# A change to a kernel

A Trainium2 kernel in raw Bass. Each change is traced through the code before it is run; then its result is given, and at the end why.

## The inputs

From the reference program:

~~~python
D_MODEL = 1024
BATCH = 1
SEQ = 256
DEPTH = 1
PLE_DIM = 256
MIX_WIDTH = D_MODEL
HG_WIDTH = D_MODEL // 2
HG_HEADS = 4
HG_DK = HG_WIDTH // HG_HEADS
HG_DV = HG_WIDTH // HG_HEADS
HG_CHUNK = 64
SB_WIDTH = MIX_WIDTH - HG_WIDTH
SB_HEADS = 8
SB_DH = SB_WIDTH // SB_HEADS
SB_BLOCK = 128
D_FF = -(-8 * D_MODEL // (3 * 256)) * 256
IN_COLS = 4 * HG_WIDTH + 3 * SB_WIDTH
EPS = 1e-6
D_MIX = D_MODEL
D_LRU = D_MIX // 2
LRU_HEADS = 8
LRU_HEAD_DIM = D_LRU // LRU_HEADS
CONV_WIDTH = 4
LRU_C = 8.0
D_GLA = D_MIX - D_LRU
GLA_HEADS = 4
GLA_DV = D_GLA // GLA_HEADS
GLA_DK = GLA_DV // 2
GLA_GATE_RANK = 16
GLA_GATE_NORM = 16.0
GLA_CHUNK = 64
N_GROUPS = 4
EXPERTS_PER_GROUP = 8
N_EXPERTS = N_GROUPS * EXPERTS_PER_GROUP
TOP_K = 2
D_EXPERT = D_MODEL // 2
MOE_BLOCK = 256
D_IN_PROJ = 2 * D_LRU + 2 * GLA_HEADS * GLA_DK + 2 * D_GLA + GLA_GATE_RANK
_drawn_inputs = setup_inputs
def setup_inputs(seed=0):
    out = dict(first_inputs(seed))
    for name, value in second_inputs(seed + 1).items():
        if name != "x":
            out[name + "_2"] = value
    return out
def setup_inputs(seed=0):
    import zlib
    import numpy as np
    out = dict(_drawn_inputs(seed))
    spreads = {}
    factors = {'conv_b_2': 3.393,
     'lru_br_2': 23.312,
     'lru_bi_2': 7.56,
     'gla_ba_2': 8.0,
     'b_coarse_2': 28.581,
     'b_fine_2': 8.0}
    for name, (base, spread) in spreads.items():
        noise = np.random.default_rng([zlib.crc32(name.encode()), seed]).standard_normal(out[name].shape)
        drawn = base * np.exp(spread * noise) if base else spread * noise
        out[name] = __import__('jax').numpy.asarray(drawn.astype(out[name].dtype))
    for name, factor in factors.items():
        out[name] = (out[name] * factor).astype(out[name].dtype)
    return out
~~~

## The kernel

This version passes the check below. Parts that the changes do not touch are left out, as marked.

~~~python
from contextlib import ExitStack
import concourse.bass as bass
from concourse import mybir
F32 = mybir.dt.float32
F32R = mybir.dt.float32r
I32 = mybir.dt.int32
U32 = mybir.dt.uint32
ALU = mybir.AluOpType
ACT = mybir.ActivationFunctionType
AX = mybir.AxisListType
P = 128
EPS = 1e-6
# ... lines 13 to 15 left out
def build_program(nc, d, out):
    T, D = d["x"].shape[1:]
    KT = D // P
    TT = T // P
    D_FF = d["w_down"].shape[1]
    IN1 = d["w_in"].shape[2]
# ... lines 22 to 24 left out
    HT = HW // P
# ... lines 26 to 28 left out
    SCALE_SB = float(SB_DH) ** -0.5
# ... lines 30 to 43 left out
    CH = 2048
    assert (T, D, DE, NE) == (256, 1024, 512, 32) and HW == 512
    ctx = ExitStack()
    with ctx:
# ... lines 48 to 59 stand in the diff
                       (("wout1", D // 512), ("pgate", D // 512), ("wout2", D // 512))):
            group, rounds = layers[0][0], 0
            for layer, n in layers:
                for j in range(2):
                    shared[f"{layer}_full{j}"] = (f"{group}_slot{j}_full", 16 * rounds)
                    shared[f"{layer}_hi{j}"] = (f"{group}_slot{j}_hi", 2 * rounds)
                    shared[f"{layer}_lo{j}"] = (f"{group}_slot{j}_lo", 2 * rounds)
# ... lines 67 to 73 stand in the diff
                "dve": ["hid_ready", "yt_out0", "yt_out1", "byt_out0", "byt_out1"],
                "pe": ["down_done", "gu_free0", "gu_free1", "d_free0", "d_free1"]}
        for names in FREE.values():
            for name in names:
# ... lines 78 to 84 stand in the diff
                ("act_b", (("lam", 3), ("glr_out", 1), ("gv_out", 2), ("ga", 5), ("ge_ready", 4),
                           ("lgate_out", 8), ("lru_a", 1), ("lru_th", 1), ("gelu_tanh", 1),
# ... lines 87 to 93 stand in the diff
                ("dve_b", (("gs_ready", 2), ("lam_v", 3), ("conv", 16), ("ls_ready", 1),
                           ("b64_ready", 8), ("b256_ready", 2), ("la_ready", 4), ("gi_ready", 1),
                           ("gelu_a", 2), ("gelu_in", 1), ("a2_ready", 1), ("lru_m", 1),
                           ("gelu_y", 1), ("u_ready", 1), ("lru_h", 4), ("og_rinv", 2),
                           ("og_normed", 2), ("x2_ready", 8), ("cs_ready", 1), ("a_set", 1),
                           ("dm_ready", 1), ("h2lo", 4), ("tbl_ready", 2), ("psel_ready", 2), ("pw_ready", 2),
# ... lines 100 to 106 stand in the diff
                          ("gl_done", 6), ("og_done", 2), ("og_ss", 2), ("lgt_done", 1), ("lg_done", 1),
                          ("tok_done", 4), ("rank_done", 1), ("xtok_done", 4), ("xs_done", 8), ("pwt_done", 2),
                          ("pw_done", 1), ("yt_done", 8), ("comb_done", 4)))):
            done = 0
            for name, n in steps:
                shared[name] = (f"{engine}_steps", done)
                done += n
        sems = {}
        def sem(name):
            name, _ = shared.get(name, (name, 0))
            if name not in sems:
                sems[name] = ctx.enter_context(nc.semaphore(name))
            return sems[name]
# ... lines 120 to 125 left out
        slot = [Wlo[:, i * CH:(i + 1) * CH] for i in range(6)]
# ... lines 127 to 129 left out
        projR = sb("projR", [P, (IN1 // P) * T])
        R24, R24_r = with_float32r("R24", [P, 3 * KT * T])
        hT = sb("hT", [P, KT * T])
        mixin = sb("mixin", [P, KT * T])
# ... lines 134 to 140 left out
        uT = R24[:, 0:KT * T]
# ... lines 142 to 147 left out
        ident = sb("ident", [P, P])
        ones = sb("ones", [P, T])
# ... lines 150 to 156 left out
        epsc = sb("epsc", [P, 1])
        vrow = sb("vrow", [P, P])
        brow = sb("brow", [P, P])
# ... lines 160 to 163 left out
        VROWS = [("attn_pre_norm", KT), ("hg_lower_gamma", 2 * HT), ("hg_out_norm", HT),
# ... lines 165 to 172 left out
        NV = at
        def v(name, k=0):
            return vec[:, VO[name] + k:VO[name] + k + 1]
        bank = [ctx.enter_context(nc.psum_tensor(f"bank{i}", [P, 512], F32)) for i in range(8)]
        def tile(region, k, n=1):
            return region[:, k * T:(k + n) * T]
# ... lines 179 to 188 left out
        crep = sb("crep", [P, KT * 36])
        csil = sb("csil", [P, KT])
        cnow = crep[:, KT * 32:KT * 36]
        def upto(name, value=1):
            _, before = shared.get(name, (name, 0))
            return sem(name), value + before
        def signal_free(e, engine):
# ... lines 196 to 202 stand in the diff
        wout2 = ("wout2", d["w_out_2"][0], D // 256, (2, 3), (6, 7, 8, 9), (2, 3), SRC_LO)
        IN2_FULL = IN2 // 256 * 256
        HALF = CH // 2
        def sp_load(sp, layer, i, j):
            name, w, _, sl = layer[:4]
            sp.dma_start(slot[sl[j]].rearrange("p (k n) -> p k n", k=KT),
                         w.rearrange("(k p) n -> p k n", p=P)[:, :, bass.ds(i * 512 + j * 256, 256)]
                         ).then_inc(sem(f"{name}_full{j}"), 16)
        def sp_dense(sp, layer):
            name, n = layer[0], layer[2]
            for j in range(2):
                sp_load(sp, layer, 0, j)
# ... lines 215 to 218 left out
        def act_hi(act, layer, i, j):
            name, sl, parts = layer[0], layer[3], layer[4]
            act.wait_ge(*upto(f"{name}_full{j}", i * 16 + 16))
            for h in range(2):
                c = slice(h * HALF, (h + 1) * HALF)
                act.activation(slot_r[parts[2 * j]][:, c], slot[sl[j]][:, c], ACT.Copy
                               ).then_inc(sem(f"{name}_hi{j}"), 1)
        def dve_lo(dve, layer, i, j):
            name, sl, parts = layer[0], layer[3], layer[4]
            for h in range(2):
                c = slice(h * HALF, (h + 1) * HALF)
                dve.wait_ge(*upto(f"{name}_hi{j}", i * 2 + (h + 1)))
                dve.tensor_tensor(slot_r[parts[2 * j + 1]][:, c], slot[sl[j]][:, c],
                                  slot_r[parts[2 * j]][:, c].bitcast(F32), ALU.subtract
                                  ).then_inc(sem(f"{name}_lo{j}"), 1)
        def act_first(act, layer):
            for j in range(2):
                act_hi(act, layer, 0, j)
        def dve_first(dve, layer):
            for j in range(2):
                dve_lo(dve, layer, 0, j)
        def act_dense(act, layer, dst, func=ACT.Copy):
            name, n, bk = layer[0], layer[2], layer[5]
            def copy_out(i, j):
                act.activation(dst[:, bass.ds(i * 1024 + j * 512, 512)], bank[bk[j]][:, :], func
                               ).then_inc(sem(f"{name}_out{j}"), 1)
            with act.Fori(1, n // 2) as i:
                for j in range(2):
                    act.wait_ge(*upto(f"{name}_done{j}", i))
                    act_hi(act, layer, i, j)
                    copy_out(i - 1, j)
            for j in range(2):
                act.wait_ge(*upto(f"{name}_done{j}", n // 2))
                copy_out(n // 2 - 1, j)
        def dve_dense(dve, layer):
            with dve.Fori(1, layer[2] // 2) as i:
                for j in range(2):
                    dve_lo(dve, layer, i, j)
        def act_source(act, name, src, at, ready):
            for b in range(4):
                ready(b)
                act.activation(tile(R24_r[:, at[0]:at[0] + KT * T], 2 * b, 2), tile(src, 2 * b, 2),
                               ACT.Copy).then_inc(sem(f"{name}_src_hi"), 1)
        def dve_source(dve, name, src, at):
            for b in range(4):
                dve.wait_ge(*upto(f"{name}_src_hi", b + 1))
                dve.tensor_tensor(tile(R24_r[:, at[1]:at[1] + KT * T], 2 * b, 2),
                                  tile(src, 2 * b, 2),
                                  tile(R24_r[:, at[0]:at[0] + KT * T], 2 * b, 2).bitcast(F32),
                                  ALU.subtract).then_inc(sem(f"{name}_src_lo"), 1)
        def pe_chunk(pe, b, parts, at, name):
            w_hi, w_lo = slot_r[parts[0]], slot_r[parts[1]]
            x_hi, x_lo = (R24_r[:, a:a + KT * T] for a in at)
            for t in range(2):
                for k in range(KT):
                    c = slice(k * 256 + t * P, k * 256 + (t + 1) * P)
                    o = b[:, t * T:(t + 1) * T]
                    pe.matmul(o, w_hi[:, c], tile(x_hi, k), start=(k == 0), stop=False)
                    pe.matmul(o, w_hi[:, c], tile(x_lo, k), start=False, stop=False)
                    mm = pe.matmul(o, w_lo[:, c], tile(x_hi, k), start=False, stop=(k == KT - 1))
            mm.then_inc(sem(name), 1)
# ... lines 280 to 287 left out
        def rms_of(name):
            return rms[:, T:2 * T] if name == "nsb" else rms[:, 0:T]
        def act_norm(act, name, src, n, width, ready, layer=None):
            for b in range(n // 2):
                ready(b)
                act.activation(tile(sq, 2 * b, 2), tile(src, 2 * b, 2), ACT.Square
                               ).then_inc(sem(f"{name}_sq"), 1)
            if layer:
                act_first(act, layer)
            act.activation(small[:, 63:64], epsc[:, :], ACT.Sqrt).then_inc(sem("root_table"), 1)
            act.wait_ge(*upto(f"{name}_ss"))
            act.activation(rms_of(name), bank[7][:, 0:T], ACT.Sqrt, bias=epsc[:, :],
                           scale=1.0 / width).then_inc(sem(f"{name}_rms"), 1)
        def pe_norm(pe, name, n):
            for k in range(n):
                if k % 2 == 0:
                    pe.wait_ge(*upto(f"{name}_sq", k // 2 + 1))
                mm = pe.matmul(bank[7][:, 0:T], ones[:, 0:P], tile(sq, k),
                               start=(k == 0), stop=(k == n - 1))
            mm.then_inc(sem(f"{name}_ss"), 1)
        def dve_norm(dve, name, src, gain, dst, n):
            dve.wait_ge(*upto(f"{name}_rms"))
            dve.reciprocal(rms_of(name), rms_of(name)).then_inc(sem(f"{name}_rinv"), 1)
            dve.wait_ge(*upto(f"{name}_rinv"))
            for k in range(n):
                dve.scalar_tensor_tensor(out=tile(dst, k), in0=tile(src, k), scalar=gain(k),
                                         in1=rms_of(name), op0=ALU.mult, op1=ALU.mult
                                         ).then_inc(sem(f"{name}_out"), 1)
# ... lines 316 to 361 left out
        ed = [uT[:, 0:1024], uT[:, 1024:2048]]
# ... lines 363 to 367 left out
        def mod_row(b):
            return mixin[:, b * 512:(b + 1) * 512]
        block = ctx.enter_context(nc.Block())
        ffn_g = d["w_gate_up"][0].rearrange("(k p) n -> p k n", p=P)
        ffn_d = d["w_down"][0].rearrange("(k p) n -> p k n", p=P)
# ... lines 373 to 407 stand in the diff
            def ffn_load(i, first):
                if not first:
                    sp.wait_ge(*upto("gate_lo", i))
                sp.dma_start(slot[0].rearrange("p (k n) -> p k n", k=KT),
                             ffn_g[:, :, bass.ds(i * 256, 256)]).then_inc(sem("gate_full"), 16)
                if not first:
                    sp.wait_ge(*upto("up_lo", i))
                sp.dma_start(slot[1].rearrange("p (k n) -> p k n", k=KT),
                             ffn_g[:, :, bass.ds(i * 256 + D_FF, 256)]).then_inc(sem("up_full"), 16)
                if not first:
                    sp.wait_ge(*upto("down_lo", i))
                sp.dma_start(slot[4].rearrange("p (k n) -> p k n", k=2),
                             ffn_d[:, bass.ds(i * 2, 2), :]).then_inc(sem("down_full"), 16)
            ffn_load(0, True)
            with sp.Fori(1, NF) as i:
                ffn_load(i, False)
            sp.dma_start(slot[5].rearrange("p (k n) -> p k n", k=PLE // P),
# ... lines 425 to 427 left out
            sp.wait_ge(*upto("wout1_lo1", 4))
# ... lines 429 to 436 stand in the diff
                for r in range(2):
# ... lines 438 to 491 left out
        def _(pool):
            pool.memset(ones[:, :], 1.0).then_inc(sem("ones_set"), 1)
            pool.memset(ident[:, :], 0.0).then_inc(sem("c0"), 1)
            pool.memset(tri_ge[:, :], 1.0).then_inc(sem("c0"), 1)
            pool.memset(tri_lt[:, :], 1.0).then_inc(sem("c0"), 1)
            pool.memset(epsc[:, :], EPS).then_inc(sem("c0"), 1)
            pool.memset(negm[:, :], -1.0).then_inc(sem("c0"), 1)
            pool.memset(bigm[:, :], 0.0).then_inc(sem("c0"), 1)
            pool.memset(lmask[:, :, :], 0.0).then_inc(sem("c0"), 1)
            pool.wait_ge(*upto("c0", 7))
# ... lines 502 to 536 left out
                               pattern=[[-GLA_CHUNK, P // GLA_CHUNK], [0, GLA_CHUNK]],
                               channel_multiplier=1).then_inc(sem("c1"), 1)
# ... lines 539 to 549 stand in the diff
                pool.memset(z, 0.0).then_inc(sem("lv_zero"), 1)
            pool.wait_ge(*upto("q_ready"))
            pool.memset(S4[:, :], 0.0).then_inc(sem("lv_zero"), 1)
# ... lines 553 to 559 stand in the diff
                      allow_small_or_imprecise_dtypes=True).then_inc(sem("iotas"), 1)
            pool.iota(iotc[:, :], pattern=[[0, TT], [1, NG]], base=0, channel_multiplier=0,
# ... lines 562 to 582 left out
            for name, part, tiles in (("h1_ready", "npost_out", 2), ("h2_ready", "nfpost_out", 2),
                                      ("h3_ready", "ple_ready", 1)):
                for b in range(4):
                    pool.wait_ge(*upto(part, tiles * (b + 1)))
# ... lines 587 to 627 left out
        def _(act):
            signal_free(act, "act")
            act.dma_start(x_tok.rearrange("p (t n) -> p t n", t=TT),
                          d["x"][0].rearrange("(t p) n -> p t n", p=P)).then_inc(sem("x_in"), 16)
            for name, n in VROWS[1::2]:
                act.dma_start(vrow[VO[name]:VO[name] + n, :], vector_rows(name)
                              ).then_inc(sem("v_in"), 16)
            act.dma_start(brow[0:6 * KT, :], d["b_ada_2"].rearrange("a (k p) -> (a k) p", p=P)
# ... lines 636 to 662 stand in the diff
            act.activation(S4[:, :], tile(projR, 0, 4), ACT.Sigmoid).then_inc(sem("hg_sig"), 1)
            act.wait_ge(*upto("f_ready", 4))
            act.activation(tile(projR, 4, 4), tile(projR, 4, 4), ACT.Sigmoid, scale=-1.0
                           ).then_inc(sem("hg_sig"), 1)
            act.activation(G4[:, :], tile(projR, 12, 4), ACT.Sigmoid).then_inc(sem("hg_sig"), 1)
            act.activation(T4[:, :], T4[:, :], ACT.Ln).then_inc(sem("g_ready"), 1)
            for n, dst in enumerate((V4, SV4)):
                for t in range(TT):
                    act.wait_ge(*upto("vtok_done", n * TT + t + 1))
                    act.activation(dst[:, t * HW:(t + 1) * HW], bank[2 + t][:, :], ACT.Copy
                                   ).then_inc(sem("vtok_ready"), 1)
            for h in range(SB_HEADS):
                act.wait_ge(*upto("z_done", h + 1))
                act.activation(zb[:, h * 384:(h + 1) * 384], bank[h % 4][:, 0:384], ACT.Copy,
                               scale=SCALE_SB).then_inc(sem("z_out"), 1)
            for li in range(len(ALL_LEVELS)):
# ... lines 679 to 682 left out
                    act.activation(lb_, zb, ACT.Abs).then_inc(sem("sp"), 1)
                elif li == 2:
                    act.wait_ge(*upto("sp", 1))
                    act.activation(lb_, lb_, ACT.Exp, scale=-1.0).then_inc(sem("sp"), 1)
# ... lines 687 to 697 stand in the diff
                act.activation(zb[:, h * 384:(h + 1) * 384], zb[:, h * 384:(h + 1) * 384], ACT.Exp
                               ).then_inc(sem("a_ready"), 1)
            for b in range(2):
                act.wait_ge(*upto("ohg_done", b + 1))
                act.activation(tile(mixin, 2 * b, 2), bank[b][:, :], ACT.Copy
                               ).then_inc(sem("ohg_out"), 1)
            act_norm(act, "nhg", mixin, HT, HW, lambda b: act.wait_ge(*upto("ohg_out", b + 1)))
            for b in range(2):
                act.wait_ge(*upto("osb_done", b + 1))
                act.activation(tile(mixin, HT + 2 * b, 2), bank[2 + b][:, :], ACT.Copy
# ... lines 708 to 722 left out
            act.activation(slot_r[6], slot[0], ACT.Copy).then_inc(sem("gate_hi"), 1)
            act.wait_ge(*upto("up_full", 16))
            act.activation(slot_r[8], slot[1], ACT.Copy).then_inc(sem("up_hi"), 1)
            act_norm(act, "nffn", hT, KT, D, lambda b: act.wait_ge(*upto("h1_ready", b + 1)))
            act.wait_ge(*upto("wout1_out1", 2))
            act_source(act, "ffn", uT, SRC_HI, lambda b: act.wait_ge(*upto("nffn_out", 2 * b + 2)))
            def ffn_parts(i, last):
# ... lines 730 to 732 left out
                if not last:
                    act.wait_ge(*upto("gate_full", i * 16 + 32))
                    act.activation(slot_r[6], slot[0], ACT.Copy).then_inc(sem("gate_hi"), 1)
                act.wait_ge(*upto("down_full", i * 16 + 16))
                act.wait_ge(*upto("down_done", i))
                act.activation(slot_r[10], slot[4], ACT.Copy).then_inc(sem("down_hi"), 1)
                act.wait_ge(*upto("hid_ready", i + 1))
                act.activation(T4_r[:, 0:512], S4[:, 512:1024], ACT.Copy).then_inc(sem("hid_hi"), 1)
                if not last:
                    act.wait_ge(*upto("up_full", i * 16 + 32))
                    act.wait_ge(*upto("up_done", i + 1))
                    act.activation(slot_r[8], slot[1], ACT.Copy).then_inc(sem("up_hi"), 1)
# ... lines 745 to 751 left out
            act_norm(act, "nfpost", mixT, KT, D, lambda b: act.wait_ge(*upto("y_out", b + 1)),
# ... lines 753 to 757 left out
            act_source(act, "pgate", hT, SRC_LO, lambda b: act.wait_ge(*upto("h2_ready", b + 1)))
            act.wait_ge(*upto("vec_ready", 2))
# ... lines 760 to 762 left out
            act.activation(lru[:, 0:HT], lru[:, 0:HT], ACT.Exp, scale=-1.0).then_inc(sem("lam"), 1)
            act.wait_ge(*upto("lam", 2))
            act.activation(lru[:, 0:HT], lru[:, 0:HT], ACT.Ln, bias=1.0).then_inc(sem("lam"), 1)
            act_dense(act, pgate, mixT, ACT.Sigmoid)
            def shift(name, mod_tile):
                for k in range(KT):
                    act.wait_ge(*upto(f"{name}_out", k + 1))
                    act.activation(tile(uT, k), tile(uT, k), ACT.Identity,
                                   bias=modT[:, mod_tile + k:mod_tile + k + 1]
                                   ).then_inc(sem(f"{name}_shift"), 1)
            act_first(act, proj2)
            act_norm(act, "nmix2", hT, KT, D, lambda b: act.wait_ge(*upto("h3_ready", b + 1)))
# ... lines 775 to 779 left out
            act.activation(glr[:, :], bank[4][0:GATE_RANK, 0:T], ACT.Copy).then_inc(sem("glr_out"), 1)
# ... lines 781 to 787 left out
            for k in range(GLA_QT):
                act.activation(lsx[:, k * T:(k + 1) * T], bank[4][:, k * T:(k + 1) * T], ACT.Identity,
                               bias=v("gla_ba_2", k)).then_inc(sem("ga"), 1)
# ... lines 791 to 800 left out
            act.activation(e2[0], b64, ACT.Exp, scale=IG).then_inc(sem("ge_ready"), 1)
            act.activation(e2[1], b64, ACT.Exp, scale=-IG).then_inc(sem("ge_ready"), 1)
            for n in range(2):
                act.wait_ge(*upto("gd_ready", 2 * n + 2))
                act.activation(e2[n], e2[n], ACT.Exp, scale=IG).then_inc(sem("ge_ready"), 1)
            for n, (b0, dst, bias) in enumerate(((0, T4, "lru_br_2"), (2, G4, "lru_bi_2"))):
                act.wait_ge(*upto("lgate_done", n + 1))
                for k in range(HT):
                    act.activation(tile(dst, k), bank[b0 + k // 2][:, (k % 2) * T:(k % 2 + 1) * T],
                                   ACT.Sigmoid, bias=v(bias, k)).then_inc(sem("lgate_out"), 1)
            act.wait_ge(*upto("la_ready", HT))
            act.activation(A8, T4[:, :], ACT.Exp).then_inc(sem("lru_a"), 1)
            act.activation(th, T4[:, :], ACT.Tanh, scale=-1.0).then_inc(sem("lru_th"), 1)
            act.wait_ge(*upto("gelu_in"))
            act.activation(gel, gel, ACT.Tanh, scale=SQRT_2_OVER_PI).then_inc(sem("gelu_tanh"), 1)
            act.wait_ge(*upto("lru_m"))
            act.activation(th, th, ACT.Sqrt).then_inc(sem("lru_root"), 1)
            act.activation(tile(projR, 16, 4), tile(projR, 16, 4), ACT.Silu
                           ).then_inc(sem("gout_ready"), 1)
            for b in range(2):
# ... lines 821 to 823 left out
                act.activation(tile(XC, 2 * b, 2), bank[b][:, :], ACT.Copy).then_inc(sem("og_out"), 1)
# ... lines 825 to 829 left out
            for b in range(2):
                act.wait_ge(*upto("og_ss", b + 1))
                act.activation(rms[:, b * 512:(b + 1) * 512], bank[2 + b][:, :], ACT.Sqrt,
                               bias=epsc[:, :], scale=1.0 / P).then_inc(sem("og_rms"), 1)
# ... lines 834 to 836 left out
            act_norm(act, "nffn2", hT, KT, D, lambda b: act.wait_ge(*upto("x2_ready", 2 * b + 2)))
            shift("nffn2", 3 * KT)
            act.wait_ge(*upto("lgt_done"))
            act.activation(lgT, bank[0][0:NL, 0:T], ACT.Copy).then_inc(sem("lgt_out"), 1)
# ... lines 841 to 861 left out
            def window(par, name, count):
# ... lines 863 to 870 left out
                act.activation(yb, bank[4 + par][:, 0:256], ACT.Copy).then_inc(sem(f"{name}y_out{par}"), 1)
# ... lines 872 to 896 left out
            for n in range(8):
                act.wait_ge(*upto("yt_done", n + 1))
                act.activation(ystok[:, n * 512:(n + 1) * 512], bank[n][:, :], ACT.Copy
                               ).then_inc(sem("yt_out"), 1)
            for t in range(TT):
                act.wait_ge(*upto("x3_ready", t * 2 + 2))
                act.activation(R24[:, t * D:(t + 1) * D], x2tok[:, t * D:(t + 1) * D], ACT.Square,
                               accum_out=rs[:, 20 + t:21 + t]).then_inc(sem("fin_ss"), 1)
                act.wait_ge(*upto("fin_ss", t + 1))
                act.activation(rs[:, 22 + t:23 + t], rs[:, 20 + t:21 + t], ACT.Sqrt, bias=epsc[:, :],
                               scale=1.0 / D).then_inc(sem("fin_rms"), 1)
        @block.tensor
# ... lines 909 to 959 stand in the diff
                for t in range(TT):
                    if n:
                        pe.wait_ge(*upto("vtok_ready", t + 1))
                    for c in range(4):
                        mm = pe.transpose(bank[2 + t][:, c * P:(c + 1) * P],
                                          half(projR, first + c, t), ident[:, :])
                    mm.then_inc(sem("vtok_done"), 1)
            pe.wait_ge(*upto("vtok_ready", 2 * TT))
            for h in range(SB_HEADS):
# ... lines 969 to 971 left out
                q, k = tile(projR, 16 + h // 2)[r, :], tile(projR, 20 + h // 2)[r, :]
# ... lines 973 to 978 stand in the diff
                if li >= 2:
                    pe.wait_ge(*upto("lv_out", 2 * (li - 1)))
                for h in range(HG_HEADS):
                    b = bank[2 * (li % 2) + h // 2]
                    for t in range(TT):
# ... lines 984 to 986 left out
                        mm = pe.matmul(b[:, (h % 2) * T + t * P:(h % 2) * T + (t + 1) * P],
                                       kd[li % 2][:, h * T + kt * P:h * T + (kt + 1) * P],
# ... lines 989 to 994 stand in the diff
            for h in range(HG_HEADS):
                for t in range(TT):
# ... lines 997 to 1002 stand in the diff
                    mm = pe.transpose(bank[4 + b][:, c * P:(c + 1) * P],
                                      mod_row(b)[:, c * P:(c + 1) * P], ident[:, :])
                mm.then_inc(sem("mod_done"), 1)
            pe.wait_ge(*upto("const", 6))
            pe.wait_ge(*upto("mod_ready", ADA_B))
# ... lines 1008 to 1053 left out
            def down(i, first, last):
                pe.wait_ge(*upto("down_lo", i + 1))
                pe.wait_ge(*upto("hid_lo", i + 1))
                for k in range(2):
                    x_hi, x_lo = T4_r[:, k * T:(k + 1) * T], T4_r[:, 512 + k * T:512 + (k + 1) * T]
                    for m in range(KT):
                        o = bank[2 + m // 2][:, (m % 2) * T:(m % 2 + 1) * T]
                        c = slice(k * D + m * P, k * D + (m + 1) * P)
                        pe.matmul(o, slot_r[10][:, c], x_hi,
                                  start=(first and k == 0 and m % 2 == 0), stop=False,
                                  skip_group_check=True)
                        pe.matmul(o, slot_r[10][:, c], x_lo, start=False, stop=False,
                                  skip_group_check=True)
# ... lines 1067 to 1084 left out
            pe.wait_ge(*upto("pT_ready"))
# ... lines 1086 to 1293 left out
            for c in range(SLOTS // P):
                for b in range(2):
                    for k in range(4):
                        mm = pe.transpose(bank[2 * c + b][:, k * P:(k + 1) * P],
                                          ysT[:, 4 * b + k, c * P:(c + 1) * P], ident[:, :])
                    mm.then_inc(sem("yt_done"), 1)
            pe.wait_ge(*upto("yt_out", 8))
            for t in range(TT):
                for b in range(2):
                    for c in range(SLOTS // P):
                        mm = pe.matmul(bank[2 * t + b][:, :], PwT[:, c, t * P:(t + 1) * P],
                                       ystok[:, c * D + b * 512:c * D + (b + 1) * 512],
                                       start=(c == 0), stop=(c == SLOTS // P - 1))
                    mm.then_inc(sem("comb_done"), 1)
        @block.vector
# ... lines 1309 to 1318 stand in the diff
            dve.wait_ge(*upto("csil_ready"))
            dve.wait_ge(*upto("ones_set"))
# ... lines 1321 to 1329 stand in the diff
                dve.tensor_scalar(tile(T4, h), tile(T4, h), small[:, 8 + h:9 + h],
                                  small[:, 4 + h:5 + h], ALU.mult, ALU.add
                                  ).then_inc(sem("f_ready"), 1)
            dve.wait_ge(*upto("hg_sig", 2))
            dve.wait_ge(*upto("proj1_out0", IN1 // 512))
            dve.tensor_tensor(tile(projR, 0, 4), tile(projR, 0, 4), S4[:, :], ALU.mult
                              ).then_inc(sem("q_ready"), 1)
            dve.wait_ge(*upto("hg_sig", 4))
            for h in range(HT):
                dve.tensor_scalar(tile(projR, 4 + h), tile(projR, 4 + h), small[:, 8 + h:9 + h], None,
# ... lines 1340 to 1456 left out
            dve.wait_ge(*upto("mod_ready", ADA_B))
# ... lines 1458 to 1489 left out
            dve.scalar_tensor_tensor(out=ls, in0=ls, scalar=0.0, in1=lsx[:, 512:1024], op0=ALU.min,
                                     op1=ALU.subtract).then_inc(sem("ls_ready"), 1)
# ... lines 1492 to 1583 left out
            for b in range(2):
                dve.wait_ge(*upto("og_rms", b + 1))
                c = slice(b * 512, (b + 1) * 512)
                dve.reciprocal(rms[:, c], rms[:, c]).then_inc(sem("og_rinv"), 1)
# ... lines 1588 to 1652 left out
            dve.tensor_tensor(val(4), val(6), val(5), ALU.subtract).then_inc(sem("dm_ready"), 1)
            for b in range(4):
                dve.wait_ge(*upto("h2tok", b + 1))
                c = slice(b * 512, (b + 1) * 512)
                dve.tensor_tensor(h2_lo[:, c], bank[4 + b][:, :], h2_hi[:, c].bitcast(F32),
                                  ALU.subtract).then_inc(sem("h2lo"), 1)
# ... lines 1659 to 1708 left out
            with dve.Fori(0, NE // 2) as i:
                for par in range(2):
# ... lines 1711 to 1714 left out
                    with dve.If(count > 0):
                        hidden(par, "", i + 1)
                        last = i + 1 if par else i
                        dve.wait_ge(*upto(f"yt_out{1 - par}", last))
                        dve.wait_ge(*upto(f"byt_out{1 - par}", last * (NWIN - 1)))
# ... lines 1720 to 1747 left out
            for t in range(TT):
                dve.wait_ge(*upto("fin_rms", t + 1))
                dve.wait_ge(*upto("gfin_in", 16))
                dve.reciprocal(rs[:, 22 + t:23 + t], rs[:, 22 + t:23 + t]).then_inc(sem("fin_rinv"), 1)
# ... lines 1752 to 1778 left out
~~~

## The check

Each version is built for the chip and then run in the instruction-level simulator with its race detector on. The run must end, and the outputs must be finite and agree with the reference within bounds. A version can fail by a data race, a semaphore race, a deadlock, NaN or inf, wrong values, a read of memory that it has not written, or a refusal by the build. The simulator fills memory that was never written with NaN and refuses most reads of bytes that still belong to an earlier tile.

## Change 1, to the kernel above

~~~diff
--- before.py
+++ after.py
@@ -48,12 +48,13 @@
         def sb(name, shape, dt=F32):
             return ctx.enter_context(nc.sbuf_tensor(name, shape, dt))
         shared, outs = {}, 0
-        for n, (norm, tiles) in enumerate((("n1", KT), ("nhg", HT), ("nsb", HT), ("npost", KT),
+        for n, (norm, tiles) in enumerate((("n1", 0), ("nhg", HT), ("nsb", HT), ("npost", KT),
                                            ("nffn", KT), ("nfpost", KT), ("nmix2", KT),
                                            ("nffn2", KT))):
             for part in ("ss", "rms", "rinv"):
                 shared[f"{norm}_{part}"] = (f"norm_{part}", n)
-            shared[f"{norm}_sq"] = ("norm_sq", outs // 2)
+            if tiles:
+                shared[f"{norm}_sq"] = ("norm_sq", outs // 2)
             shared[f"{norm}_out"] = ("norm_out", outs)
             outs += tiles
         for layers in ((("proj1", IN1 // 512), ("proj2", IN2 // 512)),
@@ -67,7 +68,7 @@
                     shared[f"{layer}_done{j}"] = (f"{group}_slot{j}_done", rounds)
                     shared[f"{layer}_out{j}"] = (f"{group}_bank{j}_out", rounds + 1)
                 rounds += n
-        for n, layer in enumerate(("proj1", "wout1", "ffn", "pgate", "proj2", "wout2")):
+        for n, layer in enumerate(("wout1", "ffn", "pgate", "proj2", "wout2")):
             for part in ("hi", "lo"):
                 shared[f"{layer}_src_{part}"] = (f"src_{part}", 4 * n)
         FREE = {"act": ["proj1_out0", "proj1_out1", "wout1_out0", "wout1_out1", "silu_ready"],
@@ -78,7 +79,7 @@
                 shared.setdefault(name, (name, 1))
         levels = 8
         for engine, steps in (
-                ("act_a", (("hT_ready", 4), ("vec_ready", 2), ("pT_ready", 1), ("lb_ready", 2),
+                ("act_a", (("vec_ready", 2), ("x_hi", 8), ("hT_ready", 4), ("pT_ready", 1), ("lb_ready", 2),
                            ("csig_ready", 1), ("hg_sig", 4), ("g_ready", 1), ("vtok_ready", 4),
                            ("z_out", 8), ("e_ready", levels), ("a_ready", 8),
                            ("ohg_out", 2), ("osb_out", 2), ("y_out", 4), ("pp_out", 4))),
@@ -87,7 +88,7 @@
                            ("lru_root", 1), ("gout_ready", 1), ("og_out", 2), ("og_sq", 2),
                            ("og_rms", 2), ("lgt_out", 1), ("ec_ready", 1), ("h2tok", 4),
                            ("e21_ready", 1), ("x2tok", 4), ("xs_out", 8), ("pwt_out", 2), ("yt_out", 8))),
-                ("dve_a", (("lbd_ready", 1), ("csil_ready", 1), ("crep_ready", 8), ("f_ready", 4),
+                ("dve_a", (("x_lo", 8), ("lbd_ready", 1), ("csil_ready", 1), ("crep_ready", 8), ("f_ready", 4),
                            ("q_ready", 1), ("k_ready", 4), ("hgate_ready", 1), ("b_ready", 4),
                            ("mod_ready", 3),
                            ("sx_ready", 8), ("ohg_ready", 1), ("ple_ready", 4))),
@@ -100,7 +101,7 @@
                            ("x3_ready", 4))),
                 ("pool_a", (("lv_zero", 5), ("z_pos", 8), ("sp_full", 8), ("lm_ready", 8),
                             ("h1_ready", 4), ("h2_ready", 4), ("h3_ready", 4))),
-                ("pe_a", (("xT_done", 4), ("vT_done", 1), ("vtok_done", 4), ("z_done", 8),
+                ("pe_a", (("vT_done", 1), ("xT_done", 4), ("pT_done", 1), ("vtok_done", 4), ("z_done", 8),
                           ("lv_done", levels + 1), ("mod_done", 3), ("sx_done", 8),
                           ("ohg_done", 2), ("osb_done", 2), ("y_done", 1), ("pp_done", 4))),
                 ("pe_b", (("glr_done", 1), ("gv_done", 2), ("ga_done", 1), ("lgate_done", 2),
@@ -196,7 +197,7 @@
             for name in FREE[engine]:
                 e.drain().then_inc(sem(name), 1)
         SRC_LO, SRC_HI = (0, KT * T), (KT * T, 2 * KT * T)
-        proj1 = ("proj1", d["w_in"][0], IN1 // 256, (0, 1), (6, 7, 8, 9), (0, 1), SRC_HI)
+        proj1 = ("proj1", d["w_in"][0], IN1 // 256, (0, 1), (6, 7, 8, 9), (0, 1), SRC_LO)
         wout1 = ("wout1", d["w_out"][0], D // 256, (2, 3), (0, 1, 4, 5), (2, 3), SRC_LO)
         pgate = ("pgate", d["ple_gate"][0], D // 256, (2, 3), (6, 7, 8, 9), (2, 3), SRC_LO)
         proj2 = ("proj2", d["w_in_2"][0], IN2 // 256, (0, 1), (6, 7, 8, 9), (0, 1), SRC_HI)
@@ -373,35 +374,40 @@
         NF = D_FF // 256
         ada_w = d["w_ada_2"][0].rearrange("(k p) n -> p k n", p=P)
         ADA_B = 6 * D // CH
-        ADA_SLOTS = ((4, 5, 10), (2, 3, 11))
-        ADA_AFTER = ((0,), (1, 2))
-        assert IN1 // 512 == KT - 1
+        ADA_GROUPS = [(b, k) for b in range(ADA_B) for k in range(KT)]
+        ADA_RING = (2, 3, 4, 5, 11, 0, 1)
+        ADA_EARLY = 5
+        XT_BANKS = (2, 3, 5, 6)
+        ADA_ROW_LEVELS = (3, 5, 7)
+        def ada_slot(g):
+            return ADA_RING[g % len(ADA_RING)]
+        def ada_round(g):
+            return g // len(ADA_RING) + 1
         @block.sync
         def _(sp):
             for name, n in VROWS[0::2]:
                 sp.dma_start(vrow[VO[name]:VO[name] + n, :], vector_rows(name)
                              ).then_inc(sem("v_in"), 16)
-            sp.wait_ge(*upto("x_in", 16))
-            def ada_load(k, par, b):
-                sp.dma_start(slot[ADA_SLOTS[par][b]],
-                             ada_w[:, bass.ds(k, 1), b * CH:(b + 1) * CH].rearrange(
-                                 "p k n -> p (k n)")).then_inc(sem(f"ada_full{b}{par}"), 16)
+            def ada_load(g):
+                b, k = ADA_GROUPS[g]
+                if g >= len(ADA_RING):
+                    sp.wait_ge(*upto("ada_done", g - len(ADA_RING) + 1))
+                sp.dma_start(slot[ada_slot(g)],
+                             ada_w[:, k, b * CH:(b + 1) * CH]
+                             ).then_inc(sem(f"ada_full{ada_slot(g)}"), 16)
             for j in range(2):
                 sp_load(sp, proj1, 0, j)
-            for k in range(2):
-                for b in range(ADA_B):
-                    ada_load(k, k, b)
-            with sp.Fori(0, (KT - 2) // 2) as i:
-                for par in range(2):
-                    r = i * 2 + (1 + par)
-                    for j in range(2):
-                        sp.wait_ge(*upto(f"proj1_lo{j}", r * 2))
-                        sp_load(sp, proj1, r, j)
-                        for b in ADA_AFTER[j]:
-                            sp.wait_ge(*upto(f"ada_done{b}", r))
-                            ada_load(r + 1, par, b)
-            for b in range(2):
-                sp.wait_ge(*upto(f"ada_done{b}", KT))
+            for i in range(1, IN1 // 512):
+                for j in range(2):
+                    sp.wait_ge(*upto(f"proj1_lo{j}", i * 2))
+                    sp_load(sp, proj1, i, j)
+                if i >= 2:
+                    ada_load(i - 2)
+            for j in range(2):
+                sp.wait_ge(*upto(f"proj1_lo{j}", IN1 // 512 * 2))
+            for g in range(ADA_EARLY, len(ADA_GROUPS)):
+                ada_load(g)
+            sp.wait_ge(*upto("ada_done", len(ADA_GROUPS)))
             sp_dense(sp, wout1)
             sp.wait_ge(*upto("wout1_done0", 2))
             sp.wait_ge(*upto("wout1_done1", 2))
@@ -429,8 +435,6 @@
             sp_dense(sp, pgate)
             sp.wait_ge(*upto("gate_lo", NF))
             sp.wait_ge(*upto("up_lo", NF))
-            for b in range(ADA_B):
-                sp.wait_ge(*upto(f"ada_done{b}", KT))
             sp.wait_ge(*upto("bd_zero", 2))
             for dst, w in ((wrb, "lru_wr_2"), (wib, "lru_wi_2")):
                 wv = d[w][0].rearrange("(n two) i j -> two i n j", two=2)
@@ -539,11 +543,6 @@
             pool.affine_select(out=lmask[:, DIAG, :], in_=lmask[:, DIAG, :],
                                compare_op=ALU.not_equal, fill=1.0, base=0, pattern=[[-1, P]],
                                channel_multiplier=1).then_inc(sem("c1"), 1)
-            pool.wait_ge(*upto("crep_ready", KT))
-            with pool.Fori(0, KT - 1) as i:
-                pool.wait_ge(*upto("ada_done2", i + 1))
-                pool.tensor_copy(cnow, crep[:, bass.ds(i * 32 + 32, 32)]
-                                 ).then_inc(sem("cnow_ready"), 1)
             pool.wait_ge(*upto("proj1_done0", IN1 // 512))
             pool.wait_ge(*upto("proj1_done1", IN1 // 512))
             for z in (kd[0], qd[0], kd[1], qd[1]):
@@ -553,7 +552,7 @@
             pool.wait_ge(*upto("vtok_done", 2 * TT))
             pool.memset(wrb[:, :], 0.0).then_inc(sem("bd_zero"), 1)
             pool.memset(wib[:, :], 0.0).then_inc(sem("bd_zero"), 1)
-            pool.wait_ge(*upto("vT_done"))
+            pool.wait_ge(*upto("pT_done"))
             pool.iota(iot[:, :], pattern=[[1, SLOTS]], base=0, channel_multiplier=0,
                       allow_small_or_imprecise_dtypes=True).then_inc(sem("iotas"), 1)
             pool.iota(iotg[:, :], pattern=[[0, TT], [1, NE]], base=0, channel_multiplier=0,
@@ -636,27 +635,39 @@
                           ).then_inc(sem("v_in"), 16)
             act.dma_start(p_tok[:, :].rearrange("p (t n) -> p t n", t=TT),
                           d["p"][0, 0].rearrange("(t p) n -> p t n", p=P)).then_inc(sem("v_in"), 16)
-            for b in range(4):
-                act.wait_ge(*upto("xT_done", b + 1))
-                act.activation(tile(hT, 2 * b, 2), bank[b][:, :], ACT.Copy
-                               ).then_inc(sem("hT_ready"), 1)
-            act.wait_ge(*upto("c0", 7))
-            act_norm(act, "n1", hT, KT, D, lambda b: act.wait_ge(*upto("hT_ready", b + 1)))
             act.wait_ge(*upto("vT_done"))
             act.activation(vec[:, 0:NV], bank[4][:, 0:NV], ACT.Copy).then_inc(sem("vec_ready"), 1)
             act.activation(badaT[:, :], bank[4][:, P:P + 6 * KT], ACT.Copy
                            ).then_inc(sem("vec_ready"), 1)
+            act.wait_ge(*upto("vec_ready", 2))
+            for k in range(KT):
+                act.wait_ge(*upto("xT_done", k // 2 + 1))
+                act.activation(tile(R24_r, k), bank[XT_BANKS[k // 2]][:, (k % 2) * T:(k % 2 + 1) * T],
+                               ACT.Copy, scale=v("attn_pre_norm", k)).then_inc(sem("x_hi"), 1)
+            act_first(act, proj1)
+            act.wait_ge(*upto("c0", 7))
+            for b in range(4):
+                act.wait_ge(*upto("x_lo", 2 * b + 2))
+                act.activation(tile(mixin, 2 * b, 2), bank[XT_BANKS[b]][:, :], ACT.Square
+                               ).then_inc(sem("n1_sq"), 1)
+            for b in range(4):
+                act.activation(tile(hT, 2 * b, 2), bank[XT_BANKS[b]][:, :], ACT.Copy
+                               ).then_inc(sem("hT_ready"), 1)
+            act.wait_ge(*upto("n1_ss"))
+            act.activation(rms_of("n1"), bank[7][:, 0:T], ACT.Sqrt, bias=epsc[:, :],
+                           scale=1.0 / D).then_inc(sem("n1_rms"), 1)
+            act.wait_ge(*upto("pT_done"))
             act.activation(pT[:, :], bank[5][:, :], ACT.Copy).then_inc(sem("pT_ready"), 1)
             act.wait_ge(*upto("lbd_ready"))
             act.activation(small[:, 4:8], small[:, 0:4], ACT.Sigmoid).then_inc(sem("lb_ready"), 1)
             act.activation(small[:, 8:12], small[:, 0:4], ACT.Sigmoid, scale=-1.0
                            ).then_inc(sem("lb_ready"), 1)
-            act.wait_ge(*upto("vec_ready", 2))
             act.activation(small[:, 16:24], vec[:, VO["c_2"]:VO["c_2"] + KT], ACT.Sigmoid
                            ).then_inc(sem("csig_ready"), 1)
-            act_first(act, proj1)
-            act_source(act, "proj1", uT, SRC_HI, lambda b: act.wait_ge(*upto("n1_out", 2 * b + 2)))
-            act_dense(act, proj1, projR)
+            with act.Fori(1, IN1 // 512) as i:
+                for j in range(2):
+                    act.wait_ge(*upto(f"proj1_done{j}", i))
+                    act_hi(act, proj1, i, j)
             act.wait_ge(*upto("proj1_out0", IN1 // 512))
             act.wait_ge(*upto("proj1_out1", IN1 // 512))
             act.activation(T4[:, :], tile(projR, 4, 4), ACT.Sigmoid).then_inc(sem("hg_sig"), 1)
@@ -687,11 +698,12 @@
                 elif li == 3:
                     act.wait_ge(*upto("sp", 2))
                     act.activation(lb_, lb_, ACT.Ln, bias=1.0).then_inc(sem("sp"), 1)
-                elif li - 4 in range(ADA_B):
-                    act.wait_ge(*upto(f"ada_done{li - 4}", KT))
-                    act.activation(mod_row(li - 4), bank[li][:, :], ACT.Copy
+                if li in ADA_ROW_LEVELS:
+                    b = ADA_ROW_LEVELS.index(li)
+                    act.wait_ge(*upto("ada_done", (b + 1) * KT))
+                    act.activation(mod_row(b), bank[4 + b][:, :], ACT.Copy
                                    ).then_inc(sem("ada_row"), 1)
-            act.wait_ge(*upto("ada_done1", KT))
+            act.wait_ge(*upto("ada_done", len(ADA_GROUPS)))
             act_first(act, wout1)
             for h in range(SB_HEADS):
                 act.wait_ge(*upto("sx_ready", h + 1))
@@ -909,51 +921,53 @@
         def _(pe):
             signal_free(pe, "pe")
             pe.wait_ge(*upto("ident_set"))
+            pe.wait_ge(*upto("v_in", 16 * (len(VROWS) + 2)))
+            pe.transpose(bank[4][:, 0:NV], vrow[0:NV, :], ident[0:NV, 0:NV])
+            pe.transpose(bank[4][:, P:P + 6 * KT], brow[0:6 * KT, :], ident[0:6 * KT, 0:6 * KT]
+                         ).then_inc(sem("vT_done"), 1)
             pe.wait_ge(*upto("x_in", 16))
             for b in range(4):
                 for k in range(2):
                     for t in range(TT):
-                        mm = pe.transpose(bank[b][:, k * T + t * P:k * T + (t + 1) * P],
+                        mm = pe.transpose(bank[XT_BANKS[b]][:, k * T + t * P:k * T + (t + 1) * P],
                                           x_tok[:, t * D + (2 * b + k) * P:t * D + (2 * b + k + 1) * P],
                                           ident[:, :])
                 mm.then_inc(sem("xT_done"), 1)
+            def ada(g):
+                b, k = ADA_GROUPS[g]
+                pe.wait_ge(*upto(f"ada_full{ada_slot(g)}", 16 * ada_round(g)))
+                for j in range(4):
+                    mm = pe.matmul(bank[4 + b][32 * j:32 * j + 32, :], crep[:, k * 32:(k + 1) * 32],
+                                   slot[ada_slot(g)][:, j * 512:(j + 1) * 512],
+                                   start=(k == 0), stop=(k == KT - 1), skip_group_check=True)
+                mm.then_inc(sem("ada_done"), 1)
+            def proj1_chunk(r, j):
+                pe.wait_ge(*upto(f"proj1_lo{j}", r * 2 + 2))
+                pe.wait_ge(*upto(f"proj1_out{j}", r))
+                pe_chunk(pe, bank[j], proj1[4][2 * j:2 * j + 2], SRC_LO, f"proj1_done{j}")
+            pe.wait_ge(*upto("x_lo", KT))
             pe.wait_ge(*upto("ones_set"))
-            pe_norm(pe, "n1", KT)
-            pe.wait_ge(*upto("v_in", 16 * (len(VROWS) + 2)))
-            pe.transpose(bank[4][:, 0:NV], vrow[0:NV, :], ident[0:NV, 0:NV])
-            pe.transpose(bank[4][:, P:P + 6 * KT], brow[0:6 * KT, :], ident[0:6 * KT, 0:6 * KT])
+            proj1_chunk(0, 0)
+            for k in range(KT):
+                if k % 2 == 0:
+                    pe.wait_ge(*upto("n1_sq", k // 2 + 1))
+                mm = pe.matmul(bank[7][:, 0:T], ones[:, 0:P], tile(mixin, k),
+                               start=(k == 0), stop=(k == KT - 1))
+            mm.then_inc(sem("n1_ss"), 1)
+            proj1_chunk(0, 1)
+            pe.wait_ge(*upto("hT_ready", 4))
             for k in range(PLE // P):
                 for t in range(TT):
                     mm = pe.transpose(bank[5][:, k * T + t * P:k * T + (t + 1) * P],
                                       p_tok[:, t * PLE + k * P:t * PLE + (k + 1) * P], ident[:, :])
-            mm.then_inc(sem("vT_done"), 1)
-            def ada(n, par, b, c, first, last):
-                pe.wait_ge(*upto(f"ada_full{b}{par}", n * 16 + 16))
-                for j in range(4):
-                    mm = pe.matmul(bank[4 + b][32 * j:32 * j + 32, :],
-                                   c, slot[ADA_SLOTS[par][b]][:, j * 512:(j + 1) * 512],
-                                   start=first, stop=last, skip_group_check=True)
-                mm.then_inc(sem(f"ada_done{b}"), 1)
+            mm.then_inc(sem("pT_done"), 1)
+            with pe.Fori(1, IN1 // 512) as r:
+                for j in range(2):
+                    proj1_chunk(r, j)
             pe.wait_ge(*upto("crep_ready", KT))
             pe.wait_ge(*upto("pT_ready"))
-            for b in range(ADA_B):
-                ada(0, 0, b, crep[:, 0:32], True, False)
-            pe.wait_ge(*upto("proj1_src_lo", 4))
-            def proj1_round(r, n, par, last):
-                for j in range(2):
-                    pe.wait_ge(*upto(f"proj1_lo{j}", r * 2 + 2))
-                    pe.wait_ge(*upto(f"proj1_out{j}", r))
-                    pe_chunk(pe, bank[j], proj1[4][2 * j:2 * j + 2], SRC_HI, f"proj1_done{j}")
-                    for b in ADA_AFTER[j]:
-                        if b == 0:
-                            pe.wait_ge(*upto("cnow_ready", r + 1))
-                        ada(n, par, b, cnow, False, last)
-            proj1_round(0, 0, 1, False)
-            with pe.Fori(1, KT // 2 - 1) as n:
-                for par in range(2):
-                    proj1_round(n * 2 + (par - 1), n, par, False)
-            for par in range(2):
-                proj1_round(KT - 3 + par, KT // 2 - 1, par, par == 1)
+            for g in range(3):
+                ada(g)
             pe.wait_ge(*upto("proj1_out0", IN1 // 512))
             pe.wait_ge(*upto("proj1_out1", IN1 // 512))
             for n, first in enumerate((8, 24)):
@@ -973,6 +987,8 @@
                 pe.matmul(bank[h % 4][:, 0:256], k[:, 0:P], q[:, 0:T], start=True, stop=True)
                 pe.matmul(bank[h % 4][:, 256:384], k[:, P:T], q[:, P:T], start=True, stop=True
                           ).then_inc(sem("z_done"), 1)
+            for g in range(3, 6):
+                ada(g)
             pe.wait_ge(*upto("z_out", SB_HEADS))
             for li, L in enumerate(ALL_LEVELS):
                 pe.wait_ge(*upto("qk_ready", 2 * li + 2))
@@ -989,6 +1005,8 @@
                                        qd[li % 2][:, h * T + qt * P:h * T + (qt + 1) * P],
                                        start=True, stop=True)
                 mm.then_inc(sem("lv_done"), 1)
+                for g in range(6 + 2 * li, 8 + 2 * li):
+                    ada(g)
             pe.wait_ge(*upto("k_ready", 4))
             pe.wait_ge(*upto("q_ready"))
             pe.wait_ge(*upto("lv_out", 2 * (len(ALL_LEVELS) - 1)))
@@ -997,6 +1015,8 @@
                     mm = pe.matmul(bank[h // 2][:, (h % 2) * T + t * P:(h % 2) * T + (t + 1) * P],
                                    half(projR, 4 + h, t), half(projR, h, t), start=True, stop=True)
             mm.then_inc(sem("lv_done"), 1)
+            for g in range(22, 24):
+                ada(g)
             for b in range(ADA_B):
                 pe.wait_ge(*upto("ada_row", b + 1))
                 for c in range(4):
@@ -1309,10 +1329,19 @@
         def _(dve):
             signal_free(dve, "dve")
             dve.wait_ge(*upto("vec_ready", 2))
+            for k in range(KT):
+                dve.wait_ge(*upto("x_hi", k // 2 * 2 + 2))
+                dve.scalar_tensor_tensor(
+                    out=tile(R24_r[:, KT * T:2 * KT * T], k),
+                    in0=bank[XT_BANKS[k // 2]][:, (k % 2) * T:(k % 2 + 1) * T],
+                    scalar=v("attn_pre_norm", k), in1=tile(R24_r, k).bitcast(F32),
+                    op0=ALU.mult, op1=ALU.subtract).then_inc(sem("x_lo"), 1)
+            dve_first(dve, proj1)
             g = VO["hg_lower_gamma"]
             dve.tensor_tensor(small[:, 0:4], vec[:, g:g + HT], vec[:, g + HT:g + 2 * HT],
                               ALU.subtract).then_inc(sem("lbd_ready"), 1)
-            dve_norm(dve, "n1", hT, lambda k: v("attn_pre_norm", k), uT, KT)
+            dve.wait_ge(*upto("n1_rms"))
+            dve.reciprocal(rms_of("n1"), rms_of("n1")).then_inc(sem("n1_rinv"), 1)
             dve.wait_ge(*upto("csig_ready"))
             dve.tensor_tensor(csil[:, :], small[:, 16:24], vec[:, VO["c_2"]:VO["c_2"] + KT], ALU.mult
                               ).then_inc(sem("csil_ready"), 1)
@@ -1321,9 +1350,20 @@
             for k in range(KT):
                 dve.tensor_scalar(crep[:, k * 32:(k + 1) * 32], ones[:, 0:32], csil[:, k:k + 1], None,
                                   ALU.mult).then_inc(sem("crep_ready"), 1)
-            dve_first(dve, proj1)
-            dve_source(dve, "proj1", uT, SRC_HI)
-            dve_dense(dve, proj1)
+            rinv1 = rms_of("n1").unsqueeze(1).to_broadcast([P, 2, T])
+            def proj1_out(i, j):
+                dve.wait_ge(*upto(f"proj1_done{j}", i + 1))
+                dve.tensor_tensor(
+                    projR[:, bass.ds(i * 1024 + j * 512, 512)].rearrange("p (t n) -> p t n", t=2),
+                    bank[j][:, :].rearrange("p (t n) -> p t n", t=2), rinv1, ALU.mult
+                ).then_inc(sem(f"proj1_out{j}"), 1)
+            dve.wait_ge(*upto("n1_rinv"))
+            with dve.Fori(1, IN1 // 512) as i:
+                for j in range(2):
+                    dve_lo(dve, proj1, i, j)
+                    proj1_out(i - 1, j)
+            for j in range(2):
+                proj1_out(IN1 // 512 - 1, j)
             dve.wait_ge(*upto("lb_ready", 2))
             dve.wait_ge(*upto("hg_sig", 1))
             for h in range(HT):
~~~

### Trace

1. Hunks in order.
- Tables: `n1` gets 0 tiles and its own `n1_sq`; `proj1_src_*` dropped; `x_hi`, `x_lo`, `pT_done` added, steps reordered.
- `proj1` source moves to `SRC_LO`, `R24` columns 0..4095.
- SP: 24 ada loads through ring slots 2,3,4,5,11,0,1; one `ada_done`; later ada waits removed.
- Pool: `cnow` loop removed; iota waits on `pT_done`.
- ACT: `x_hi` from banks 2,3,5,6; squares into `mixin`; `hT` copies; `act_hi` loop; ada rows at levels 3,5,7.
- PE: vector transposes first; own norm; ada groups spread through attention, banks 4..6.
- DVE: `x_lo`; reciprocal; `proj1_out` evacuates banks 0,1 with `rinv1`.

2. Do the shared counters follow program order? ACT increments `vec_ready` (1..2), `x_hi` (3..10), `hT_ready` (11..14), `pT_ready` 15, `lb_ready` 16..17, `csig_ready` 18, as in `act_a`; `n1_sq`, `n1_rms`, `proj1_hi` are other semaphores. DVE: `x_lo` 1..8, `lbd_ready` 9, `csil_ready` 10, `crep_ready` 11..18. PE: `vT_done` 1, `xT_done` 2..5, `pT_done` 6. With `n1` at 0 tiles, `nhg_sq` and `nhg_out` start at 0, and nothing increments `norm_sq` or `norm_out` for `n1`. `n1_ss`, `n1_rms`, `n1_rinv` are still incremented once each. `wout1_src_*` starts at 0, matching the removal of both source calls. All offsets agree.

3. Do two engines meet in an XT bank? The Trainium skill, "PSUM — Partial Sum Buffer", counts read against read as a collision. ACT k=0,1 read bank 2 after `xT_done` 1. DVE k=0,1 wait `x_hi` `k // 2 * 2 + 2` = 2, after both; k=6,7 wait 8. The Square for b waits `x_lo` `2 * b + 2`, so ACT returns to a bank only after DVE has left it, and the `hT` copies follow all four waits. PE rewrites bank 5 after `pe.wait_ge(*upto("hT_ready", 4))`. Bank 4 is read under `vT_done`, attached to the second transpose; the Trainium skill, "TensorE: Matmul & The Clock Gate", states that matmuls end in program order, so the first is covered.

4. New operands and first writers. `v("attn_pre_norm", k)` is an SBUF column written by the `vec_ready` copy; both ACT and DVE wait `vec_ready` 2 first. The `x_lo` instruction has one PSUM input, one SBUF input, an SBUF scalar. PE reads both `R24_r` halves after `x_lo` 8, which follows `x_hi` 8. `mixin` tiles 0..7 are written by the squares before `n1_sq` 1..4. `epsc` is under `c0` 7, `ones` under `ones_set`, `p_tok` under the `v_in` wait now at the top. The builder's handling of a pointer scale with `ACT.Copy`, and of `to_broadcast`, is not printed. The placement of `x_tok` is left out, so overlap with `R24[:, 0:4096]` cannot be tested.

5. Does the start-up chain lock? PE `proj1_chunk(0, 0)` needs `proj1_lo0` 2: `dve_first` follows `x_lo` and needs `act_first`, which follows `x_hi` and needs only SP's first loads. `n1_ss` needs `n1_sq`, after `x_lo`. DVE's `n1_rms` wait comes after `dve_first` and `lbd_ready`. ACT's `pT_done` needs `proj1_chunk(0, 1)` and `hT_ready` 4, both earlier. `csig_ready` then releases DVE. The chain runs forward throughout.

6. The proj1 loop, `IN1 // 512` = 7. Trip 1, j=0: SP waits `proj1_lo0` 2 and reloads slot 0; ACT waits `proj1_done0` 1, writes `slot_r[6]`; DVE writes `slot_r[7]` after `hi0` 3,4, then evacuates round 0; PE waits `lo0` 4 and `out0` raw 2. Trip 6: `lo` 14, `out` raw 7. The tail `proj1_out(6, j)` waits `done` 7, writes columns up to 6·1024+512+512 = 7168 = 28·256, and brings `out` to raw 8, which the later waits need.

7. Is `proj1_out{j}` ambiguous with two incrementing engines? ACT's `signal_free` gives the first count. DVE's first increment needs `proj1_done{j}` 1, which follows PE's wait for raw 1, so only ACT's count can meet that wait. ACT's later `proj2` increments follow its own wait for raw 8. The order is total.

8. Values. The projection is linear, so scaling by the gain before and by 1/rms after equals the old order. `rms` holds one value per token column on every partition (ones matmul); a bank holds two output tiles of T tokens, and `rinv1` repeats over the middle dim. `x_lo` is x·gain minus the rounded part. `dve.wait_ge(*upto("n1_rinv"))` covers the same-engine read. `nhg` rewrites `rms[:, 0:T]` after ACT's waits on `proj1_out`. `ed` lies in `R24[:, 0:2048]`, now read by PE; ACT and DVE both pass round-7 waits before the attention code.

9. The ada ring. i=2..6 load g=0..4 into slots 2,3,4,5,11. g=5,6 take slots 0,1 after `proj1_lo{j}` 14. g=7 waits `ada_done` 1 and reuses slot 2, PE waiting `ada_full2` 32. g=14: slot 2, `ada_done` 8, 48. g=23: slot 4, `ada_done` 17, 64. One DMA is in flight per semaphore. PE issues g 0..2, 3..5, then 6..21 over li=0..7 (`levels = 8`), then 22,23: all 24 in order. `wout1` loads and `act_first(act, wout1)` follow `ada_done` 24, which also replaces the removed SP waits and precedes `ffn_load`. Whether attention buffers alias slots 0,1,4,5,11 is decided in omitted lines.

10. Banks 4..6 as accumulators. g=0 follows `pT_ready` (raw 15), which is after the reads of banks 4, 5, 6. Each j writes its own quadrant with `start=(k == 0)`, so the clears do not cross. The printed matmuls in between use banks 0..3. The `mod_done` transposes wait `ada_row` b+1. `crep[:, k * 32:(k + 1) * 32]` is the data `cnow` held, under `crep_ready` 8.

11. Can ACT's row waits lock the levels? li=3 needs `ada_done` 8 (PE li=0); li=5 needs 16 (PE li=4); li=7 needs 24, after PE li=7, `qk_ready` 16 and `lv_out` 14. The new `if` stands last in the loop body and nothing after the loop increments `e_ready`, so all eight are issued before that wait. The DVE lines producing `qk_ready` and `lv_out` are left out; the printed lines give no cycle.

12. Pool's removed loop took the `crep_ready` and `ada_done2` waits with it; the memsets keep their `proj1_done` waits. Semaphores: seven `ada_full`, one `ada_done`, `n1_sq` replace six, three and `cnow_ready`, one fewer.

13. No printed line yields a fault. The riskiest new accesses are the ACT/DVE reads of the XT banks, closed by `x_hi` `k // 2 * 2 + 2` and `x_lo` `2 * b + 2`, and the slot reuse, closed by `upto("ada_done", g - len(ADA_RING) + 1)`. Residual risk lies in unprinted aliases (a data race) and new operand forms (a refusal). The version is expected to pass.

Verdict before the run: it passes the check (chance of passing: 73 in 100).

### Result

The version passed the check. It also gave the right result on a Trainium2 chip.

## Why change 1 passed

A near version failed with a data race:

~~~text
PsumBankConflict: PSUM bank conflict (core 0): DVE READ(bank2) and the earlier Activation READ(bank2) both use PSUM bank 2, partitions 0-31, and nothing orders them: the earlier instruction is Activation instruction #15 and engine DVE is only synchronized with Activation instructions through #14.
Prior Instruction I-728 : ACT Activation wait:S[pe_a_steps]>=2 out=[dt.float32r@R24_r_51_set+256:[[6144, 128], [1, 256]]] in=[dt.float32@bank2_set+256:[[512, 128], [1, 256]], 0, dt.float32@vec_set+1:[[128, 128], [1, 1]], 0] func=ActivationFunctionType.Copy  update:S[act_a_steps]++1
[cut]
~~~

From that version to this one:

~~~diff
--- before.py
+++ after.py
@@ -379,5 +379,5 @@
         ADA_EARLY = 5
         XT_BANKS = (2, 3, 5, 6)
-        ADA_ROW_LEVELS = (3, 5, 8)
+        ADA_ROW_LEVELS = (3, 5, 7)
         def ada_slot(g):
             return ADA_RING[g % len(ADA_RING)]
@@ -648,4 +648,5 @@
             act.wait_ge(*upto("c0", 7))
             for b in range(4):
+                act.wait_ge(*upto("x_lo", 2 * b + 2))
                 act.activation(tile(mixin, 2 * b, 2), bank[XT_BANKS[b]][:, :], ACT.Square
                                ).then_inc(sem("n1_sq"), 1)
@@ -1330,5 +1331,5 @@
             dve.wait_ge(*upto("vec_ready", 2))
             for k in range(KT):
-                dve.wait_ge(*upto("x_hi", k + 1))
+                dve.wait_ge(*upto("x_hi", k // 2 * 2 + 2))
                 dve.scalar_tensor_tensor(
                     out=tile(R24_r[:, KT * T:2 * KT * T], k),
~~~

The riskiest new code is the pair of readers on `XT_BANKS`: ACT writes the `x_hi` parts and DVE the `x_lo` parts from the same banks, two 256-column tiles per bank. The Trainium skill, "PSUM — Partial Sum Buffer", states that two engines on one bank and quadrant collide, read against read and at disjoint columns too.

The near version waited `x_hi` `k + 1`. DVE's k=0 read of bank 2 then followed only ACT's k=0 copy, and nothing ordered it against ACT's k=1 copy, which reads the other half. The message names that copy: `I-728` reads `bank2_set+256` with `vec_set+1`, and DVE is synchronized through #14, not #15. The DVE instruction is cut; it is likely the k=0 `scalar_tensor_tensor`. Here `k // 2 * 2 + 2` gives 2,2,4,4,6,6,8,8, so DVE enters a bank after both ACT copies.

The added `act.wait_ge(*upto("x_lo", 2 * b + 2))` closes the return: the Square reads `bank[XT_BANKS[b]]` only after DVE's two reads of it, and the `hT` copies come after all four waits. Removing that wait alone: not run. The remaining line of the diff, `ADA_ROW_LEVELS` from `(3, 5, 8)` to `(3, 5, 7)`, has no part in the reported bank 2 conflict. In the earlier kernel only ACT read the transposed banks, so no such order was needed. The chip run gave the right result.

The trace in hindsight. The forecast was right. Step 3 decided it: it applied the read-against-read rule and closed both directions with `k // 2 * 2 + 2` and `2 * b + 2`, the lines the near version lacked.

Steps 4, 9 and 11 rested on left-out lines, as did the `ed` ordering in step 8. The result settles them for this version: the pointer scale with `ACT.Copy` and `to_broadcast` were built, no race was reported on `x_tok`, `ed` or the ring slots, and the row wait at li=7 did not lock.

To carry over. When a change gives a PSUM bank a second reading engine, count the waits per bank, not per tile: the second engine waits for every read of that bank by the first, and the first waits again before it returns to the bank.
